# A change to a kernel

A Trainium2 kernel in raw Bass. Each change is traced through the code before it is run; then its result is given, and at the end why.

## The inputs

From the reference program:

~~~python
D_MODEL = 1024
BATCH = 1
SEQ = 256
DEPTH = 2
D_MIX = D_MODEL
D_CONV = D_MIX // 4
D_LRU = D_MIX // 4
D_ATTN = D_MIX // 2
CONV_KERNEL = 31
LRU_HEADS = 4
LRU_HEAD_DIM = D_LRU // LRU_HEADS
LRU_CONV = 4
LRU_C = 8.0
HEAD_DIM = 64
N_Q_HEADS = D_ATTN // HEAD_DIM
N_KV_HEADS = 2
GQA_REP = N_Q_HEADS // N_KV_HEADS
KV_DIM = N_KV_HEADS * HEAD_DIM
WINDOW = 128
BLOCK = 128
REL_BUCKETS = 32
REL_MAX_DIST = 128
D_FF = 2816
ALPHA = (2.0 * DEPTH) ** 0.25
BETA = (8.0 * DEPTH) ** -0.25
LN_EPS = 1e-5
D_IN = 2 * D_CONV + 2 * D_LRU + D_ATTN + 2 * KV_DIM
DEPTH_2 = 1
GRID_W = 64
CTX_LEN = 256
ATT_HEADS = 8
ATT_KV_HEADS = 2
ATT_GROUPS = ATT_HEADS // ATT_KV_HEADS
ATT_DIM = ATT_HEADS * HEAD_DIM
KV_DIM_2 = ATT_KV_HEADS * HEAD_DIM
ROPE_BASE = 10000.0
ATT_SCALE = HEAD_DIM ** -0.5
NEG_INF = -1e30
RWKV_HEADS = 8
RWKV_DIM = RWKV_HEADS * HEAD_DIM
DECAY_LORA = 64
ICL_LORA = 64
GATE_LORA = 128
GN_EPS = 64e-5
N_EXPERTS = 32
TOP_K = 4
D_EXPERT = D_MODEL
SWIGLU_LIMIT = 7.0
def setup_inputs(seed=0):
    out = dict(first_inputs(seed))
    for name, value in second_inputs(seed + 1).items():
        if name != "x":
            out[name + "_2"] = value
    return out
def setup_inputs(seed=0):
    import zlib
    import numpy as np
    out = dict(_drawn_inputs(seed))
    spreads = {}
    factors = {'conv_dw_b': 3.121,
     'conv_ln_b': 4.797,
     'lru_ba': 6.479,
     'lru_bx': 8.0,
     'attn_sinks': 8.0,
     'g_post_ffn_2': 4.015,
     'att_sinks_2': 8.0,
     'w2_f_2': 3.088,
     'ln_x_b_2': 3.653,
     'b_router_2': 2.857,
     'b_gate_up_2': 8.0,
     'b_down_2': 8.0}
    for name, (base, spread) in spreads.items():
        noise = np.random.default_rng([zlib.crc32(name.encode()), seed]).standard_normal(out[name].shape)
        drawn = base * np.exp(spread * noise) if base else spread * noise
        out[name] = jnp.asarray(drawn.astype(out[name].dtype))
    for name, factor in factors.items():
        out[name] = (out[name] * factor).astype(out[name].dtype)
    return out
~~~

## The kernel

This version passes the check below. Parts that the changes do not touch are left out, as marked.

~~~python
from contextlib import ExitStack
import math
import numpy as np
import concourse.bass as bass
from concourse import mybir
F32 = mybir.dt.float32
BF16 = mybir.dt.bfloat16
I32 = mybir.dt.int32
ALU = mybir.AluOpType
ACT = mybir.ActivationFunctionType
AX = mybir.AxisListType
P = 128
T = 256
D = 1024
KD = D // P
LAYERS = 2
F = 2816
FCH = F // 256
TAPS, LTAPS = 31, 4
HEADS = 8
BLK = 2048
RING = 6
ALPHA = (2.0 * LAYERS) ** 0.25
LN_EPS = 1e-5
RMS_EPS = 1e-6
GN_EPS = 64e-5
NEG = -1e30
EXPERTS = 32
CAP = 64
PASSES = T // CAP
EXTRA = 16
CH = 64
NSEQ = 2
ZT = 37
FFN_BLOCKS = 3 * FCH
IN_BLOCKS = 7
OUT_BLOCKS = 4
LAYER_BLOCKS = 2 * FFN_BLOCKS + IN_BLOCKS + OUT_BLOCKS
ADA_BLOCKS = 24
PROJ_BLOCKS = 19
UP_BLOCKS = 4
EXPERT_BLOCKS = 12
ADA0 = LAYERS * LAYER_BLOCKS
PROJ0 = ADA0 + ADA_BLOCKS
UP0 = PROJ0 + PROJ_BLOCKS
OUT0 = UP0 + UP_BLOCKS
MOE0 = OUT0 + OUT_BLOCKS
BLOCKS = MOE0 + EXPERTS * EXPERT_BLOCKS
def layout(entries):
    at, out = 0, {}
    for name, n in entries:
        out[name] = (at, n)
        at += n
    return out, at
VEC, NVEC = layout(
# ... lines 56 to 65 left out
CON, NCON = layout([("ident", P), ("ones_d", P), ("ones_c", P), ("heads_mean", P),
# ... lines 67 to 70 left out
def steps(*names):
    return {name: n + 1 for n, name in enumerate(names)}
def constants():
    def bucket(d):
        if d < 16:
            return d
        v = np.float32(np.log(np.float32(d) / np.float32(16))) / np.float32(math.log(8.0)) * np.float32(16)
        return min(16 + int(v), 31)
    c = np.zeros((P, NCON), np.float32)
    def put(name, a):
        at, n = CON[name]
        c[:a.shape[0], at:at + n] = a.reshape(a.shape[0], n)
# ... lines 83 to 86 left out
    same = (i[:, None] // 64) == (i[None, :] // 64)
# ... lines 88 to 116 left out
        both = np.concatenate([strict, incl], 1) * 1.0
# ... lines 118 to 128 left out
def bass_two_blocks(nc, weights, vectors, consts, x_t, ctx_t, moe_bias, out, stop=99):
    ctx = ExitStack()
    with ctx:
        def sb(name, shape, dt=F32):
            return ctx.enter_context(nc.sbuf_tensor(name, shape, dt))
        def sem(name):
            return ctx.enter_context(nc.semaphore(name))
        ps = ctx.enter_context(nc.psum_tensor("ps", [P, 8, 512], F32))
        ring = sb("ring", [P, RING, BLK])
        vec = sb("vec", [P, NVEC])
        con = sb("con", [P, NCON])
        X = sb("X", [P, KD, T])
        EPS2 = sb("EPS2", [P, 4])
        arena = sb("arena", [P, 30868])
        rel_scratch = nc.dram_tensor("rel_scratch", [HEADS, P, 384], F32, kind="Internal").ap()
        def V(name, i=0, n=None):
            at, m = VEC[name]
            return vec[:, at + i:at + i + (1 if n is None else n)]
        def C(name):
            at, m = CON[name]
            return con[:, at:at + m]
        ident = C("ident")
        def area(start, *shape):
            n = int(np.prod(shape))
            a = arena[:, start:start + n]
            if len(shape) == 1:
                return a, start + n
            names = "abcd"[:len(shape)]
            return a.rearrange("p (" + " ".join(names) + ") -> p " + " ".join(names),
                               **{k: s for k, s in zip(names[1:], shape[1:])}), start + n
# ... lines 159 to 182 left out
        LT, o = area(o, 6, 2 * LAYERS)
        RV, o = area(o, 384)
        ZERO, o = area(o, 640)
        first_end = o
        zero16 = ZERO[:, :].bitcast(BF16)
        zl, zr = zero16[:, 0:P], zero16[:, P:P + 512]
        H, _ = area(0, KD, NSEQ, T)
        HSQ, _ = area(4096, KD, NSEQ, T)
        SH, _ = area(0, 15, NSEQ, T)
        ZR, _ = area(8192, 15, NSEQ, T + 2)
        G, _ = area(15932, 16, T)
# ... lines 194 to 200 left out
        assert o <= 24124
        SM, o = area(24124, 600)
        ADA = SM[:, 0:96].rearrange("p (c s) -> p c s", s=2)
        SILC = SM[:, 96:112].rearrange("p (k s) -> p k s", s=2)
        GS = SM[:, 112:128].rearrange("p (k s) -> p k s", s=2)
        GF = SM[:, 128:136]
        GP = SM[:, 136:144]
        GQ = SM[:, 144:152]
        PC = SM[:, 152:184].rearrange("p (t c) -> p t c", t=4)
        TOT = SM[:, 184:216].rearrange("p (t c) -> p t c", t=4)
        M4 = SM[:, 216:248].rearrange("p (h a) -> p h a", a=4)
        MX = SM[:, 248:256]
        ES2 = SM[:, 256:264]
        DN2 = SM[:, 264:272]
        TN = SM[:, 272:273]
# ... lines 216 to 219 left out
        KK, _ = area(8192, 4, 8 * CH)
        BF, _ = area(10240, 4, 8 * CH)
        LL, _ = area(12288, 4, 8 * CH)
# ... lines 223 to 227 left out
        AR, _ = area(20028, 4, 8, 2, CH)
        KF, _ = area(26260, 4, 8 * CH)
        VM, _ = area(28308, 8, 4, CH)
# ... lines 231 to 235 left out
        UU, _ = area(25748, 4, CH)
        STT, _ = area(26004, 4, CH)
        Y = SH[:, 0:4, 0, :]
        KS = SH[:, 8:12, 0, :]
        MG, _ = area(0, KD, T)
        MH, _ = area(2048, KD, T)
        EB0 = sb("EB", [P, 2, 4, CH])
        MTS, BKS, XZS, WWS, EBS = (MT0, MT1), (BK0, BK1), (XZ0, XZ1), (WW0, WW1), (EB0, EB1)
        RESET = sb("RESET", [P, 8, CH], BF16)
        YO, _ = area(20028, 4, T)
        YQ, _ = area(21052, 4, T)
        YB, _ = area(22076, 4, T)
        HT, _ = area(2048, 2, D)
        small, _ = area(4096, 256)
        LG = small[:, 0:64].rearrange("p (n e) -> p n e", n=2)
        MK = small[:, 64:128].rearrange("p (n e) -> p n e", n=2)
        EX = small[:, 128:192].rearrange("p (n e) -> p n e", n=2)
        RK = small[:, 192:256].rearrange("p (n e) -> p n e", n=2)
        TR, _ = area(4352, EXPERTS, EXPERTS)
        CM, _ = area(5376, EXPERTS, EXPERTS)
        CN, _ = area(6400, EXPERTS, EXPERTS)
        small2, _ = area(7424, 768)
        turns = EXPERTS + EXTRA + 1
        SLOT = small2[:, 0:2 * turns].rearrange("p (n e) -> p n e", n=2)
        GT = small2[:, 2 * turns:4 * turns].rearrange("p (n e) -> p n e", n=2)
        R2 = small2[:, 4 * turns:4 * turns + 6]
        SS = small2[:, 4 * turns + 6:4 * turns + 10]
        FLAG = small2[:, 4 * turns + 10:4 * turns + 11].bitcast(I32)
        WHO = small2[:, 4 * turns + 12:4 * turns + 12 + EXTRA].bitcast(I32)
        PICK = small2[:, 4 * turns + 40:5 * turns + 40]
        small3, _ = area(24724, 1024)
        PART = small3[:, 0:192].rearrange("p (n a) -> p n a", n=2)
        OVER = small3[:, 192:288].rearrange("p (a e) -> p a e", e=EXPERTS)
        TURN = small3[:, 288:384].rearrange("p (a e) -> p a e", e=EXPERTS)
        MORE = small3[:, 384:416]
        UPTO = small3[:, 416:448]
# ... lines 272 to 274 left out
        WHOF = small3[:, 832:848]
        SELJ, _ = area(17408, EXTRA, 96)
        PROD, _ = area(18944, EXTRA, 96)
        YT, _ = area(8192, 2, D)
        ON, _ = area(10240, 2, P)
        PTE, _ = area(10496, 2, P)
        XE, _ = area(11264, KD, P)
        AC, _ = area(13312, 2, 256)
        TG, _ = area(14336, 256)
        TU, _ = area(14592, 256)
        SGM, _ = area(14848, 256)
        AT_, _ = area(15360, 4, P)
        YBE, _ = area(16384, 512)
        BR, _ = area(17408, 3 * D)
# ... lines 289 to 293 left out
        SELG, SELD = SEa[:, 0:32].bitcast(BF16), SEa[:, 64:96].bitcast(BF16)
        XT, _ = area(26260, 2, D)
        GR, _ = area(28308, D)
        GB, _ = area(29332, KD, P)
        slot_loaded = [sem(f"slot_loaded{i}") for i in range(RING)]
        block_used = sem("block_used")
# ... lines 300 to 315 left out
        tile_done = sem("tile_done")
        glu_half, y_sum, y_all = sem("glu_half"), sem("y_sum"), sem("y_all")
        extra_ready = sem("extra_ready")
        lam_exp, rel_ready, rv_ready, rv_stored, bias_loaded = (sem(n) for n in ("lam_exp", "rel_ready", "rv_ready", "rv_stored", "bias_loaded"))
        dve_chain, act_chain = sem("dve_chain"), sem("act_chain")
        ctx_loaded = sem("ctx_loaded")
        z_copied = sem("z_copied")
# ... lines 323 to 339 left out
        PE_STEP = steps("h_ms", "rot_done", "vk_done", "kk_sum", "vm_done", "y_mean", "rb_sum", "gl_done",
             "y_var", "mix_ms", "f_ms", "lg_done", "pos_done")
        act_step = sem("act_step")
        ACT_STEP = steps("silc_ready", "h_sq", "h_std", "vk_copied", "kk_sq", "tanh_ready", "kk_std",
# ... lines 344 to 346 left out
        DVE_STEP = steps("pads_ready", "h_ready", "rot_read", "kk_raw", "kk_used", "rb_ready", "y_centred",
             "rw_ready", "mg_ready", "xm_ready", "f_ready", "gb_ready", "mask_ready", "lg_shift",
             "moe_ready", "y_ss", "y_final")
        block = ctx.enter_context(nc.Block())
        LB = [l * LAYER_BLOCKS for l in range(LAYERS)]
        @block.sync
        def _(sp):
            sp.dma_start(X[:, :, :], x_t).then_inc(x_loaded, 16)
            sp.dma_start(vec[:, :], vectors).then_inc(vec_loaded, 16)
            sp.dma_start(con[:, :], consts).then_inc(con_loaded, 16)
            for s in range(RING):
                sp.dma_start(ring[:, s, :], weights[s, :, :]).then_inc(slot_loaded[s], 16)
            nblk = BLOCKS if stop > 98 else {1: FFN_BLOCKS, 2: FFN_BLOCKS + 11, 3: 154, 4: 154+24}.get(stop, MOE0)
            rounds = nblk // RING
            with sp.Fori(1, rounds) as r:
                for s in range(RING):
                    sp.wait_ge(block_used, r * RING + (s - RING + 1))
                    sp.dma_start(ring[:, s, :], weights[r * RING + s, :, :]).then_inc(slot_loaded[s], 16)
            for b in range(rounds * RING, nblk):
                sp.wait_ge(block_used, b - RING + 1)
                sp.dma_start(ring[:, b % RING, :], weights[b, :, :]).then_inc(slot_loaded[b % RING], 16)
            if stop > 98:
                sp.wait_ge(extra_ready, 1)
                extra = sp.value_load(FLAG[0:1, 0:1], min_val=0, max_val=EXTRA - 1)
                with sp.If(extra > 0):
                    with sp.Fori(0, extra) as t:
                        who = sp.value_load(WHO[0:1, bass.ds(t, 1)], min_val=0, max_val=EXPERTS - 1)
                        for j in range(EXPERT_BLOCKS):
                            b = BLOCKS + j
                            sp.wait_ge(block_used, t * EXPERT_BLOCKS + (b - RING + 1))
                            sp.dma_start(ring[:, b % RING, :], weights[who * EXPERT_BLOCKS + (MOE0 + j), :, :]).then_inc(slot_loaded[b % RING], 16)
            sp.wait_ge(out_stored, 16)
        @block.gpsimd
        def _(pool):
            pool.wait_ge(rv_ready, 1)
            pool.dma_start(rel_scratch, RV[0:HEADS, :].unsqueeze(1).broadcast_to([HEADS, P, 384])).then_inc(rv_stored, 16)
            pool.wait_ge(rv_stored, 16)
            for h in range(HEADS):
                band = bass.AP(rel_scratch.tensor, h * P * 384 + 127, [[383, P], [1, 256]])
                own = bass.AP(rel_scratch.tensor, h * P * 384 + 127 + P, [[383, P], [1, P]])
                pool.dma_start(BT[:, h, 0, :], own).then_inc(bias_loaded, 16)
                pool.dma_start(BT[:, h, 1:3, :].rearrange("p a b -> p (a b)"), band).then_inc(bias_loaded, 16)
            if stop > 3:
                pool.wait_ge(x_ready, 6)
                pool.dma_start(H[:, :, 0, :], ctx_t).then_inc(ctx_loaded, 16)
            pool.wait_ge(x_ready, 6 if stop > 2 else [1, 2][stop - 1])
            if stop > 98:
                pool.wait_ge(dve_step, DVE_STEP["f_ready"])
                pool.dma_start(BR[0:96, :], moe_bias).then_inc(bias_in, 16)
                nc.gpsimd.memset(TR[:, :, :], 1.0).then_inc(tri_one, 1)
                pool.wait_ge(tri_one, 1)
                nc.gpsimd.affine_select(out=TR[:, :, :], in_=TR[:, :, :], compare_op=ALU.is_gt, fill=0.0, base=0,
                                        pattern=[[1, EXPERTS], [-1, EXPERTS]], channel_multiplier=0).then_inc(tri_ready, 1)
                pool.wait_ge(dve_step, DVE_STEP["y_final"])
                pool.dma_start(out, YT[:, :, :].rearrange("p n d -> p (n d)")).then_inc(out_stored, 16)
            if stop in (96, 97, 98):
                pool.wait_ge(dve_step, DVE_STEP["f_ready"])
            if stop < 99:
                pool.dma_start(out.rearrange("p (a b) -> p a b", b=T), X[:, :, :]).then_inc(out_stored, 16)
        @block.tensor
        def _(pe):
            mm = nc.tensor.matmul
            def loaded(b):
                if isinstance(b, int):
                    pe.wait_ge(slot_loaded[b % RING], 16 * (b // RING + 1))
            def W(b, k):
                return ring[:, b % RING, :].rearrange("p (k n) -> p k n", k=k)
            def ffn(n, base):
                def chunk_gate_up(slot, turns, J, buf):
                    for which in range(2):
                        s = (slot + which) % RING
                        pe.wait_ge(slot_loaded[s], turns[which])
                        if which == 0 and J is not None:
                            pe.wait_ge(hidden_ready, J)
                        w = ring[:, s, :].rearrange("p (k n) -> p k n", k=KD)
                        dst = ps[:, 4 + 2 * which + buf, :].rearrange("p (f t) -> p f t", f=2)
                        for f in range(2):
                            for k in range(KD):
                                last = mm(dst[:, f, :], w[:, k, f * P:(f + 1) * P], X[:, k, :],
                                          start=(k == 0), stop=(k == KD - 1))
                        last.then_inc(block_used, 1)
                def chunk_down(slot, turn, J1, buf):
                    pe.wait_ge(slot_loaded[slot % RING], turn)
                    pe.wait_ge(hidden_ready, J1 + 1)
                    w = ring[:, slot % RING, :].rearrange("p (f n) -> p f n", f=2)
                    for f in range(2):
                        for d in range(KD):
                            last = mm(acc8[:, d, :], w[:, f, d * P:(d + 1) * P], HF[:, buf, f, :],
                                      start=False, stop=False, skip_group_check=True)
                    last.then_inc(block_used, 1)
                for b in range(4):
                    mm(ps[:, b, :], zl, zr, start=True, stop=False, skip_group_check=True)
                J0 = n * FCH
                def turn(b):
                    return 16 * (b // RING + 1)
                chunk_gate_up(base, [turn(base), turn(base + 1)], J0 if n else None, J0 % 2)
                with pe.Fori(0, (FCH - 1) // 2) as i:
                    for h in range(2):
                        b = base + 2 + 3 * h
                        chunk_gate_up(b, [i * 16 + turn(b), i * 16 + turn(b + 1)], i * 2 + (J0 + 1 + h), (J0 + 1 + h) % 2)
                        chunk_down(b + 2, i * 16 + turn(b + 2), i * 2 + (J0 + 1 + h), (J0 + h) % 2)
                chunk_down(base + 2 + 3 * (FCH - 1), turn(base + 2 + 3 * (FCH - 1)), J0 + FCH, (J0 + FCH - 1) % 2)
            acc8 = ps[:, 0:4, :].rearrange("p b (a t) -> p (b a) t", a=2)
            def ln(m):
                pe.wait_ge(sum_ready, m + 1)
                for k in range(KD):
                    last = mm(ps[:, 4, 0:T], C("ones_d"), X[:, k, :], start=(k == 0), stop=(k == KD - 1))
                last.then_inc(mean_ready, 1)
                pe.wait_ge(squared, m + 1)
                for k in range(KD):
                    last = mm(ps[:, 5, 0:T], C("ones_d"), XS[:, k, :], start=(k == 0), stop=(k == KD - 1))
                last.then_inc(var_ready, 1)
                pe.wait_ge(x_ready, m + 1)
            def mixer(l):
                base = LB[l] + FFN_BLOCKS
                for b in range(IN_BLOCKS):
                    loaded(base + b)
                    if b >= 4:
                        pe.wait_ge(u_copied, l * IN_BLOCKS + b - 3)
                    w = W(base + b, KD)
                    dst = ps[:, 4 + b % 4, :].rearrange("p (f t) -> p f t", f=2)
                    for f in range(2):
                        for k in range(KD):
                            last = mm(dst[:, f, :], w[:, k, f * P:(f + 1) * P], X[:, k, :],
                                      start=(k == 0), stop=(k == KD - 1))
                    last.then_inc(block_used, 1)
                pe.wait_ge(u_copied, (l + 1) * IN_BLOCKS)
                for n in range(2):
                    last = nc.tensor.transpose(ps[:, 4, n * P:(n + 1) * P], U[:, 13, n * P:(n + 1) * P], ident)
# ... lines 476 to 488 left out
                        last = mm(ps[:, h % 4, lo:hi], U[g * 64:g * 64 + 64, 8 + t, n * P:(n + 1) * P],
                                  U[g * 64:g * 64 + 64, 12, 0:(n + 1) * P], start=True, stop=True)
                    last.then_inc(score_ready, 1)
                pe.wait_ge(prob_ready, l + 1)
                pe.wait_ge(vt_copied, l + 1)
                pe.wait_ge(lru_acts, l + 1)
                for q in range(6):
                    if q >= 4:
                        pe.wait_ge(pt_copied, l * 6 + q - 3)
                    for i in range(4):
# ... lines 499 to 506 left out
                        for j in range(n + 1):
                            last = mm(dst, VT[:, j, g * 64:g * 64 + 64], PT[:, h, n + j, :], start=(j == 0), stop=(j == n))
                last.then_inc(attn_ready, 1)
                pe.wait_ge(conv_ready, l + 1)
                for t in range(2):
                    last = mm(ps[:, 4, 0:T], C("ones_c"), CV[:, t, :], start=(t == 0), stop=(t == 1))
                last.then_inc(cmean_ready, 1)
# ... lines 514 to 517 left out
                pe.wait_ge(attn_copied, l + 1)
                pe.wait_ge(lru_done, l + 1)
                pe.wait_ge(conv_done, l + 1)
                base += IN_BLOCKS
                for b in range(OUT_BLOCKS):
                    loaded(base + b)
                    w = W(base + b, KD)
                    for f in range(2):
                        for k in range(KD):
                            last = mm(acc8[:, 2 * b + f, :], w[:, k, f * P:(f + 1) * P], YC[:, k, :],
                                      start=(k == 0), stop=(k == KD - 1))
                    last.then_inc(block_used, 1)
            def order(d):
                return list(range(8)) if d == 0 else [3, 2, 1, 0, 7, 6, 5, 4]
            def two(hp):
                return slice(hp * 64, hp * 64 + 64)
            def second():
                pe.wait_ge(act_step, ACT_STEP["silc_ready"])
                for b in range(ADA_BLOCKS):
                    loaded(ADA0 + b)
                    w = W(ADA0 + b, KD)
                    for f in range(2):
                        c = 2 * b + f
                        for k in range(KD):
                            last = mm(ps[:, 6, 2 * c:2 * c + 2], w[:, k, f * P:(f + 1) * P], SILC[:, k, :], start=(k == 0), stop=(k == KD - 1))
                    last.then_inc(block_used, 1)
                pe.wait_ge(act_step, ACT_STEP["h_sq"])
                for k in range(KD):
                    last = mm(ps[:, 7, :], C("ones_d"), HSQ[:, k, :, :].rearrange("p s t -> p (s t)"), start=(k == 0), stop=(k == KD - 1))
# ... lines 547 to 618 left out
                for d in range(2):
# ... lines 620 to 628 left out
                    for m in range(4):
                        Q = 4 * d + m
# ... lines 631 to 675 left out
                        for x, c in enumerate(pair):
                            i = 2 * m + x
                            B = d * 8 + i
                            MT, BK, XZ = MTS[x], BKS[x], XZS[x]
# ... lines 680 to 781 left out
                def gather(E1):
                    pe.wait_ge(onehot_ready, E1)
                    for k in range(KD):
                        for n in range(2):
                            last = mm(ps[:, 2 + k // 4, (k % 4) * P:(k % 4 + 1) * P], HT[:, n, k * P:(k + 1) * P], ON[:, n, :], start=(n == 0), stop=(n == 1))
                    last.then_inc(gather_done, 1)
                def combine(E):
                    pe.wait_ge(yb_ready, E + 1)
                    pe.wait_ge(comb_read, E * 2 + 1)
                    for n in range(2):
                        for half in range(2):
                            last = mm(ps[:, (6, 2)[n] + half, :], PTE[two(half), n, :], YBE[two(half), :], start=True, stop=True)
                        last.then_inc(comb_done, 1)
# ... lines 795 to 845 left out
            for l in range(LAYERS):
# ... lines 847 to 851 left out
                ln(3 * l + 1)
                if stop == 2:
                    return
                ffn(2 * l + 1, LB[l] + FFN_BLOCKS + IN_BLOCKS + OUT_BLOCKS)
                ln(3 * l + 2)
            if stop > 3:
                second()
# ... lines 859 to 861 left out
        def _(act):
            A = nc.scalar.activation
            def ffn(n, base):
                def silu(used, buf, prev):
                    act.wait_ge(block_used, used)
                    if prev is not None:
                        act.wait_ge(hidden_ready, prev + 1)
                    A(SG[:, buf, :, :].rearrange("p f t -> p (f t)"), ps[:, 4 + buf, :], ACT.Silu).then_inc(silu_ready, 1)
                J0 = n * FCH
                silu(base + 1, J0 % 2, J0 - 1 if n else None)
                with act.Fori(0, (FCH - 1) // 2) as i:
                    for h in range(2):
                        silu(i * 6 + (base + 3 + 3 * h), (J0 + 1 + h) % 2, i * 2 + (J0 + h))
            def ln(m):
                act.wait_ge(centred, m + 1)
                A(XS[:, :, :], X[:, :, :], ACT.Square).then_inc(squared, 1)
                act.wait_ge(var_ready, m + 1)
                A(ST[:, 0, 0:T], ps[:, 5, 0:T], ACT.Sqrt, bias=EPS2[:, 0:1]).then_inc(std_ready, 1)
            def mixer(l):
                for b in range(IN_BLOCKS):
                    act.wait_ge(block_used, LB[l] + FFN_BLOCKS + b + 1)
                    src = ps[:, 4 + b % 4, :].rearrange("p (f t) -> p f t", f=2)
                    if b == 1:
                        A(U[:, 2:4, :], src, ACT.Sigmoid).then_inc(u_copied, 1)
                    elif b == 2:
                        A(XB[:, :, LTAPS - 1:], src, ACT.Copy).then_inc(u_copied, 1)
                    else:
                        A(U[:, 2 * b:2 * b + 2, :], src, ACT.Copy).then_inc(u_copied, 1)
                act.wait_ge(vt_ready, l + 1)
                A(VT[:, :, :].rearrange("p a b -> p (a b)"), ps[:, 4, 0:2 * P], ACT.Copy).then_inc(vt_copied, 1)
                act.wait_ge(lru_gates, l + 1)
                for which, bias in ((0, "ba"), (1, "bx")):
                    for t in range(2):
                        last = A(LR[:, which, t, :], ps[:, 6 + which, t * T:(t + 1) * T], ACT.Sigmoid, bias=V(f"{bias}{l}", t))
                        last.then_inc(act_chain, 1)
                act.wait_ge(act_chain, l * 4 + 4)
                for t in range(2):
                    A(LR[:, 2, t, :], LR[:, 0, t, :], ACT.Exp, scale=LC[:, 2 * l + t:2 * l + t + 1])
                    last = A(LR[:, 3, t, :], LR[:, 0, t, :], ACT.Tanh, scale=LN_[:, 2 * l + t:2 * l + t + 1])
                A(LR[:, 7, :, :], U[:, 6:8, :], ACT.Gelu_apprx_tanh).then_inc(lru_acts, 1)
                act.wait_ge(score_shifted, l + 1)
                A(SC[:, :, :, :], SC[:, :, :, :], ACT.Exp)
                A(ES[:, :, :], ES[:, :, :], ACT.Exp).then_inc(exp_ready, 1)
                act.wait_ge(lru_m2, l + 1)
                A(LR[:, 4, :, :], LR[:, 3, :, :], ACT.Sqrt).then_inc(lru_mult, 1)
                for q in range(6):
                    act.wait_ge(pt_ready, l * 6 + q + 1)
                    A(PT[:, :, :, :].rearrange("p h a b -> p (h a b)")[:, q * 512:(q + 1) * 512], ps[:, 4 + q % 4, :],
                      ACT.Copy).then_inc(pt_copied, 1)
                act.wait_ge(attn_ready, l + 1)
                A(YC[:, 4:8, :].rearrange("p (b a) t -> p b (a t)", a=2), ps[:, 0:2, :], ACT.Copy).then_inc(attn_copied, 1)
                act.wait_ge(cc_ready, l + 1)
                A(CQ[:, :, :], CV[:, :, :], ACT.Square).then_inc(csq_ready, 1)
                act.wait_ge(cvar_ready, l + 1)
                A(ST[:, 1, 0:T], ps[:, 5, 0:T], ACT.Sqrt, bias=EPS2[:, 0:1]).then_inc(cstd_ready, 1)
                act.wait_ge(cnorm_ready, l + 1)
                for t in range(2):
                    last = A(YC[:, t, :], CV[:, t, :], ACT.Silu, scale=V(f"cln_g{l}", t), bias=V(f"cln_b{l}", t))
                last.then_inc(conv_done, 1)
            def second():
                act.wait_ge(x_ready, 6)
                A(SILC[:, :, :], V("c", 0, 16).rearrange("p (k s) -> p k s", s=2), ACT.Silu).then_inc(act_step, 1)
                act.wait_ge(ctx_loaded, 16)
                for s_, src in enumerate((H[:, :, 0, :], X[:, :, :])):
                    last = A(HSQ[:, :, s_, :], src, ACT.Square)
# ... lines 927 to 929 left out
                for c in range(ZT):
                    if c % 2 == 0:
                        act.wait_ge(tile_done, c // 2 + 1)
                    else:
                        act.wait_ge(block_used, PROJ0 + c // 2 + 1)
                    if c == 0:
                        act.wait_ge(dve_step, DVE_STEP["pads_ready"])
# ... lines 937 to 967 left out
                for d in range(2):
# ... lines 969 to 982 left out
                    for m in range(4):
                        Q = 4 * d + m
# ... lines 985 to 993 left out
                        for x in range(2):
                            B = 2 * Q + x
# ... lines 996 to 1014 left out
            def moe():
# ... lines 1016 to 1023 left out
                def tokens(E1):
                    act.wait_ge(gather_done, E1)
                    A(XE[:, :, :].rearrange("p k n -> p (k n)"), ps[:, 2:4, :].rearrange("p b n -> p (b n)"), ACT.Copy).then_inc(xe_ready, 1)
                act.sem_inc(yb_ready, 1)
                tokens(1)
                def expert(E, used):
                    for c in range(2):
# ... lines 1031 to 1033 left out
                        if c == 0:
                            act.wait_ge(pt_turned, E + 1)
                            A(PTE[:, :, :].rearrange("p n s -> p (n s)"), ps[:, 6, 0:2 * P], ACT.Copy).then_inc(pte_ready, 1)
                    tokens(E + 2)
                    act.wait_ge(act_turned, E + 1)
                    A(AT_[:, :, :].rearrange("p k n -> p (k n)"), ps[:, 4, :], ACT.Copy).then_inc(actt_ready, 1)
                    act.wait_ge(block_used, used + EXPERT_BLOCKS)
                    A(YBE[:, :], ps[:, 5, :], ACT.Copy).then_inc(yb_ready, 1)
                with act.Fori(0, EXPERTS) as E:
                    expert(E, E * EXPERT_BLOCKS + MOE0)
# ... lines 1044 to 1050 left out
                    last = A(SS[:, n:n + 1], SS[:, n:n + 1], ACT.Sqrt, bias=EPS2[:, 1:2], scale=1.0 / D)
                last.then_inc(act_step, 1)
            act.wait_ge(vec_loaded, 16)
            act.wait_ge(zero_ready, 1)
            A(LT[:, 0, :], V("lam", 0, 2 * LAYERS), ACT.Abs).then_inc(lam_abs, 1)
            act.wait_ge(lam_abs, 1)
            A(LT[:, 1, :], LT[:, 0, :], ACT.Exp, scale=-1.0).then_inc(lam_exp, 1)
            act.wait_ge(lam_exp, 1)
            for l in range(LAYERS):
# ... lines 1060 to 1064 left out
                ln(3 * l + 1)
                if stop == 2:
                    return
                ffn(2 * l + 1, LB[l] + FFN_BLOCKS + IN_BLOCKS + OUT_BLOCKS)
                ln(3 * l + 2)
            if stop > 3:
                second()
# ... lines 1072 to 1074 left out
        def _(dve):
            v = nc.vector
            chain = [0]
            def link(ins):
                chain[0] += 1
                ins.then_inc(dve_chain, 1)
                dve.wait_ge(dve_chain, chain[0])
            acc8 = ps[:, 0:4, :].rearrange("p b (a t) -> p (b a) t", a=2)
            def ffn(n, base):
                def hidden(J1, buf, used):
                    dve.wait_ge(silu_ready, J1)
                    dve.wait_ge(block_used, used)
                    v.tensor_tensor(HF[:, buf, :, :].rearrange("p f t -> p (f t)"), ps[:, 6 + buf, :],
                                    SG[:, buf, :, :].rearrange("p f t -> p (f t)"), ALU.mult).then_inc(hidden_ready, 1)
                J0 = n * FCH
                hidden(J0 + 1, J0 % 2, base + 2)
                with dve.Fori(0, (FCH - 1) // 2) as i:
                    for h in range(2):
                        hidden(i * 2 + (J0 + 2 + h), (J0 + 1 + h) % 2, i * 6 + (base + 4 + 3 * h))
            def ln(m, scale, used):
                dve.wait_ge(block_used, used)
                link(v.tensor_scalar(XS[:, :, :], acc8, scale, None, ALU.mult))
                v.scalar_tensor_tensor(out=X[:, :, :], in0=X[:, :, :], scalar=ALPHA, in1=XS[:, :, :],
                                       op0=ALU.mult, op1=ALU.add).then_inc(sum_ready, 1)
                dve.wait_ge(mean_ready, m + 1)
                link(v.tensor_copy(ST[:, 2, 0:T], ps[:, 4, 0:T]))
                v.tensor_tensor(X[:, :, :], X[:, :, :], ST[:, 2, 0:T].unsqueeze(1).broadcast_to([P, KD, T]),
                                ALU.subtract).then_inc(centred, 1)
                dve.wait_ge(std_ready, m + 1)
                link(v.reciprocal(ST[:, 3, 0:T], ST[:, 0, 0:T]))
                dve.wait_ge(squared, m + 1)
                link(v.tensor_tensor(X[:, :, :], X[:, :, :], ST[:, 3, 0:T].unsqueeze(1).broadcast_to([P, KD, T]), ALU.mult))
                for k in range(KD):
                    last = v.tensor_scalar(X[:, k, :], X[:, k, :], V("ln_g", m * KD + k), V("ln_b", m * KD + k), ALU.mult, ALU.add)
                last.then_inc(x_ready, 1)
# ... lines 1110 to 1174 left out
            def second():
                dve.wait_ge(x_ready, 6)
                v.memset(ZR[:, :, :, 0:1], 0.0)
                v.memset(ZR[:, :, :, T + 1:T + 2], 0.0).then_inc(dve_step, 1)
                link(v.memset(RESET[:, :, :], 1.0))
                v.memset(RESET[:, :, 0:1], 0.0)
                dve.wait_ge(block_used, ADA0 + ADA_BLOCKS)
                link(v.tensor_tensor(ADA[:, :, :], ps[:, 6, 0:96].rearrange("p (c s) -> p c s", s=2),
                                     V("b_ada", 0, 48).unsqueeze(2).broadcast_to([P, 48, 2]), ALU.add))
                for s_ in range(2):
                    link(v.scalar_tensor_tensor(out=GS[:, :, s_], in0=ADA[:, 8:16, s_], scalar=1.0, in1=V("g_pre_mix", 0, 8), op0=ALU.add, op1=ALU.mult))
                link(v.tensor_tensor(GP, ADA[:, 16:24, 1], V("g_post_mix", 0, 8), ALU.mult))
                link(v.scalar_tensor_tensor(out=GF, in0=ADA[:, 32:40, 1], scalar=1.0, in1=V("g_pre_ffn", 0, 8), op0=ALU.add, op1=ALU.mult))
                link(v.tensor_tensor(GQ, ADA[:, 40:48, 1], V("g_post_ffn", 0, 8), ALU.mult))
                dve.wait_ge(act_step, ACT_STEP["h_std"])
                link(v.reciprocal(RS[:, :, :], RS[:, :, :]))
                v.tensor_tensor(H[:, :, 0, :], H[:, :, 0, :], RS[:, 0, :].unsqueeze(1).broadcast_to([P, KD, T]), ALU.mult)
# ... lines 1192 to 1242 left out
                for d in range(2):
# ... lines 1244 to 1283 left out
                    def over(a):
                        return a.unsqueeze(1).broadcast_to([P, 4, CH])
                    chunks = list(range(8)) if d == 0 else [3, 2, 1, 0, 7, 6, 5, 4]
                    for m in range(4):
                        Q = 4 * d + m
                        def edge(n, x):
                            v.tensor_tensor(EBS[x][:, n % 2, :, :], MTS[x][:, :, 0, :], over(level[:, n, :]), ALU.mult).then_inc(e_ready, 1)
# ... lines 1291 to 1316 left out
                        for x in range(2):
                            i, c = 2 * m + x, chunks[2 * m + x]
                            B = 2 * Q + x
# ... lines 1320 to 1371 left out
            def YO_at(c):
                return SH[:, 0:4, 0, (c % 4) * CH:(c % 4 + 1) * CH]
            def moe():
# ... lines 1375 to 1416 left out
                def onehot(E):
                    for n in range(2):
                        last = v.tensor_scalar(ON[:, n, :], C("iota"), SLOT[:, n, bass.ds(E, 1)], None, ALU.is_equal)
                    last.then_inc(onehot_ready, 1)
                def select(dst, E, done):
                    v.tensor_copy(dst[0:96, :], PICK[0:96, bass.ds(E, 1)].broadcast_to([96, 64])).then_inc(done, 1)
                def add_expert(E, added):
                    for n in range(2):
                        dve.wait_ge(comb_done, E * 2 + (n + 1))
                        y = YT[:, n, :]
                        b = (6, 2)[n]
                        v.scalar_tensor_tensor(out=y, in0=ps[:, b:b + 2, :].rearrange("p b n -> p (b n)"), scalar=GT[:, n, bass.ds(E, 1)], in1=y,
                                               op0=ALU.mult, op1=ALU.add).then_inc(added, 1)
# ... lines 1430 to 1489 left out
                dve.sem_inc(dve_step, 1)
                dve.wait_ge(act_step, ACT_STEP["y_root"])
                link(v.reciprocal(SS[:, 2:4], SS[:, 0:2]))
                for n in range(2):
# ... lines 1494 to 1499 left out
            v.memset(YP[:, :, 0:TAPS - 1], 0.0)
            v.memset(XB[:, :, 0:LTAPS - 1], 0.0)
            v.memset(RV[0:HEADS, :], NEG)
            link(v.memset(ZERO[:, :], 0.0))
            dve.sem_inc(zero_ready, 1)
            dve.wait_ge(lam_exp, 1)
            link(v.tensor_scalar(LT[:, 2, :], LT[:, 1, :], 2.0, None, ALU.add))
# ... lines 1507 to 1520 left out
            for l in range(LAYERS):
                ffn(2 * l, LB[l])
                ln(3 * l, 0.5, LB[l] + FFN_BLOCKS)
                if stop == 1:
                    return
                mixer(l)
                ln(3 * l + 1, 1.0, LB[l] + FFN_BLOCKS + IN_BLOCKS + OUT_BLOCKS)
                if stop == 2:
                    return
                ffn(2 * l + 1, LB[l] + FFN_BLOCKS + IN_BLOCKS + OUT_BLOCKS)
                ln(3 * l + 2, 0.5, LB[l + 1] if l + 1 < LAYERS else ADA0)
            if stop > 3:
                second()
            if stop > 98:
                moe()
def _lay_out(inputs):
    f = {k: np.asarray(v) for k, v in inputs.items()}
    def cols(a):
        a = np.ascontiguousarray(a).reshape(-1, P)
        return a.T
    def rows(a):
        a = np.asarray(a).reshape(1, -1)
        return np.broadcast_to(a, (P, a.shape[1]))
    def top(a):
        z = np.zeros((P,) + a.shape[1:], a.dtype)
        z[:a.shape[0]] = a
        return z
    def by_k(w):
        k = w.shape[0] // P
        return w.reshape(k, P, w.shape[1]).transpose(1, 0, 2).reshape(P, -1)
    vec = np.zeros((P, NVEC), np.float32)
    def put(name, a):
        at, n = VEC[name]
        vec[:, at:at + n] = a
# ... lines 1555 to 1577 left out
    W = np.zeros((BLOCKS, P, BLK), np.float32)
    at = 0
    def cols_block(w, c):
        return by_k(w[:, c * 256:(c + 1) * 256])
# ... lines 1582 to 1637 left out
        at = MOE0 + e * EXPERT_BLOCKS
# ... lines 1639 to 1645 left out
def _program(nc, arrays, stop=99):
    args = {n: nc.dram_tensor(n, a.shape, mybir.dt.from_np(a.dtype), kind="ExternalInput").ap()
            for n, a in arrays.items()}
    out = nc.dram_tensor("out", (P, 2048), F32, kind="ExternalOutput").ap()
    bass_two_blocks(nc, args["weights"], args["vectors"], args["consts"], args["x_t"], args["ctx_t"],
                    args["moe_bias"], out, stop)
def kernel(**inputs):
    import concourse.bacc as _bacc
    from concourse.bass_utils import run_bass_kernel_spmd as _run
    arrays = _lay_out(inputs)
    nc = _bacc.Bacc("TRN2", target_bir_lowering=False, num_devices=1)
    _program(nc, arrays)
    r = _run(nc, [arrays], core_ids=[0])
    return r.results[0]["out"].reshape(P, 2, D).transpose(1, 0, 2).reshape(1, T, D)
~~~

## The check

Each version is built for the chip and then run in the instruction-level simulator with its race detector on. The run must end, and the outputs must be finite and agree with the reference within bounds. A version can fail by a data race, a semaphore race, a deadlock, NaN or inf, wrong values, a read of memory that it has not written, or a refusal by the build. The simulator fills memory that was never written with NaN and refuses most reads of bytes that still belong to an earlier tile.

## Change 1, to the kernel above

~~~diff
--- before.py
+++ after.py
@@ -35,8 +35,10 @@
 FFN_BLOCKS = 3 * FCH
 IN_BLOCKS = 7
 OUT_BLOCKS = 4
+ADA_BLOCKS = 24
+ADA_PART = 6
 LAYER_BLOCKS = 2 * FFN_BLOCKS + IN_BLOCKS + OUT_BLOCKS
-ADA_BLOCKS = 24
+TURN_BLOCKS = LAYER_BLOCKS + 2 * ADA_PART
 PROJ_BLOCKS = 19
 UP_BLOCKS = 4
 EXPERT_BLOCKS = 12
@@ -183,7 +185,10 @@
         LT, o = area(o, 6, 2 * LAYERS)
         RV, o = area(o, 384)
         ZERO, o = area(o, 640)
+        ADR, o = area(o, 6 * T)
+        ADT, o = area(o, 96)
         first_end = o
+        assert o <= 30868
         zero16 = ZERO[:, :].bitcast(BF16)
         zl, zr = zero16[:, 0:P], zero16[:, P:P + 512]
         H, _ = area(0, KD, NSEQ, T)
@@ -201,7 +206,6 @@
         assert o <= 24124
         SM, o = area(24124, 600)
         ADA = SM[:, 0:96].rearrange("p (c s) -> p c s", s=2)
-        SILC = SM[:, 96:112].rearrange("p (k s) -> p k s", s=2)
         GS = SM[:, 112:128].rearrange("p (k s) -> p k s", s=2)
         GF = SM[:, 128:136]
         GP = SM[:, 136:144]
@@ -241,6 +245,7 @@
         MH, _ = area(2048, KD, T)
         EB0 = sb("EB", [P, 2, 4, CH])
         MTS, BKS, XZS, WWS, EBS = (MT0, MT1), (BK0, BK1), (XZ0, XZ1), (WW0, WW1), (EB0, EB1)
+        SILP = EB0[:, :, :, :].rearrange("p s a b -> p (s a) b")
         RESET = sb("RESET", [P, 8, CH], BF16)
         YO, _ = area(20028, 4, T)
         YQ, _ = area(21052, 4, T)
@@ -316,6 +321,7 @@
         tile_done = sem("tile_done")
         glu_half, y_sum, y_all = sem("glu_half"), sem("y_sum"), sem("y_all")
         extra_ready = sem("extra_ready")
+        silp_zeroed, ada_copied, ada_turned, ada_kept = (sem(n) for n in ("silp_zeroed", "ada_copied", "ada_turned", "ada_kept"))
         lam_exp, rel_ready, rv_ready, rv_stored, bias_loaded = (sem(n) for n in ("lam_exp", "rel_ready", "rv_ready", "rv_stored", "bias_loaded"))
         dve_chain, act_chain = sem("dve_chain"), sem("act_chain")
         ctx_loaded = sem("ctx_loaded")
@@ -348,7 +354,17 @@
              "rw_ready", "mg_ready", "xm_ready", "f_ready", "gb_ready", "mask_ready", "lg_shift",
              "moe_ready", "y_ss", "y_final")
         block = ctx.enter_context(nc.Block())
-        LB = [l * LAYER_BLOCKS for l in range(LAYERS)]
+        LB = [l * TURN_BLOCKS for l in range(LAYERS)]
+        def stored(i):
+            l, j = divmod(i, TURN_BLOCKS)
+            if l >= LAYERS:
+                return i
+            first = FFN_BLOCKS + IN_BLOCKS
+            if j < first:
+                return l * LAYER_BLOCKS + j
+            if j < first + 2 * ADA_PART:
+                return ADA0 + l * 2 * ADA_PART + j - first
+            return l * LAYER_BLOCKS + j - 2 * ADA_PART
         @block.sync
         def _(sp):
             sp.dma_start(X[:, :, :], x_t).then_inc(x_loaded, 16)
@@ -356,9 +372,13 @@
             sp.dma_start(con[:, :], consts).then_inc(con_loaded, 16)
             for s in range(RING):
                 sp.dma_start(ring[:, s, :], weights[s, :, :]).then_inc(slot_loaded[s], 16)
-            nblk = BLOCKS if stop > 98 else {1: FFN_BLOCKS, 2: FFN_BLOCKS + 11, 3: 154, 4: 154+24}.get(stop, MOE0)
+            nblk = BLOCKS
             rounds = nblk // RING
-            with sp.Fori(1, rounds) as r:
+            ordered = -(-PROJ0 // RING)
+            for b in range(RING, ordered * RING):
+                sp.wait_ge(block_used, b - RING + 1)
+                sp.dma_start(ring[:, b % RING, :], weights[stored(b), :, :]).then_inc(slot_loaded[b % RING], 16)
+            with sp.Fori(ordered, rounds) as r:
                 for s in range(RING):
                     sp.wait_ge(block_used, r * RING + (s - RING + 1))
                     sp.dma_start(ring[:, s, :], weights[r * RING + s, :, :]).then_inc(slot_loaded[s], 16)
@@ -457,6 +477,20 @@
                     last = mm(ps[:, 5, 0:T], C("ones_d"), XS[:, k, :], start=(k == 0), stop=(k == KD - 1))
                 last.then_inc(var_ready, 1)
                 pe.wait_ge(x_ready, m + 1)
+            def ada_rows(q, bank):
+                base = LB[q // 2] + FFN_BLOCKS + IN_BLOCKS + (q % 2) * ADA_PART
+                if q == 0:
+                    pe.wait_ge(act_step, ACT_STEP["silc_ready"])
+                for some, place in ((range(4), 0), (range(4, 6), 2 * (q % 2))):
+                    for i in some:
+                        loaded(base + i)
+                    for k in range(KD):
+                        for i in some:
+                            g = i % 4 + place
+                            last = mm(ps[32 * g:32 * g + 32, bank, (i // 4) * T:(i // 4 + 1) * T], SILP[:, k, 0:32], W(base + i, KD)[:, k, :],
+                                      start=(k == 0), stop=(k == KD - 1))
+                            if k == KD - 1:
+                                last.then_inc(block_used, 1)
             def mixer(l):
                 base = LB[l] + FFN_BLOCKS
                 for b in range(IN_BLOCKS):
@@ -489,9 +523,11 @@
                         last = mm(ps[:, h % 4, lo:hi], U[g * 64:g * 64 + 64, 8 + t, n * P:(n + 1) * P],
                                   U[g * 64:g * 64 + 64, 12, 0:(n + 1) * P], start=True, stop=True)
                     last.then_inc(score_ready, 1)
+                ada_rows(2 * l, 5)
                 pe.wait_ge(prob_ready, l + 1)
                 pe.wait_ge(vt_copied, l + 1)
                 pe.wait_ge(lru_acts, l + 1)
+                pe.wait_ge(ada_copied, 2 * l + 1)
                 for q in range(6):
                     if q >= 4:
                         pe.wait_ge(pt_copied, l * 6 + q - 3)
@@ -507,6 +543,18 @@
                         for j in range(n + 1):
                             last = mm(dst, VT[:, j, g * 64:g * 64 + 64], PT[:, h, n + j, :], start=(j == 0), stop=(j == n))
                 last.then_inc(attn_ready, 1)
+                ada_rows(2 * l + 1, 6)
+                if l == LAYERS - 1:
+                    pe.wait_ge(ada_copied, 2 * LAYERS)
+                    for q in range(2 * LAYERS):
+                        for i in range(ADA_PART):
+                            g, at = (i, q * T) if i < 4 else (2 * (q % 2) + i - 4, 4 * T + (q // 2) * T)
+                            for f in range(2):
+                                c = 2 * (q * ADA_PART + i) + f
+                                rows32 = slice(32 * g, 32 * g + 32)
+                                last = mm(ps[:, 7, 2 * c:2 * c + 2], ADR[rows32, at + f * P:at + (f + 1) * P], ident[rows32, 32 * g:32 * g + 2],
+                                          start=True, stop=True)
+                    last.then_inc(ada_turned, 1)
                 pe.wait_ge(conv_ready, l + 1)
                 for t in range(2):
                     last = mm(ps[:, 4, 0:T], C("ones_c"), CV[:, t, :], start=(t == 0), stop=(t == 1))
@@ -518,7 +566,7 @@
                 pe.wait_ge(attn_copied, l + 1)
                 pe.wait_ge(lru_done, l + 1)
                 pe.wait_ge(conv_done, l + 1)
-                base += IN_BLOCKS
+                base += IN_BLOCKS + 2 * ADA_PART
                 for b in range(OUT_BLOCKS):
                     loaded(base + b)
                     w = W(base + b, KD)
@@ -532,15 +580,6 @@
             def two(hp):
                 return slice(hp * 64, hp * 64 + 64)
             def second():
-                pe.wait_ge(act_step, ACT_STEP["silc_ready"])
-                for b in range(ADA_BLOCKS):
-                    loaded(ADA0 + b)
-                    w = W(ADA0 + b, KD)
-                    for f in range(2):
-                        c = 2 * b + f
-                        for k in range(KD):
-                            last = mm(ps[:, 6, 2 * c:2 * c + 2], w[:, k, f * P:(f + 1) * P], SILC[:, k, :], start=(k == 0), stop=(k == KD - 1))
-                    last.then_inc(block_used, 1)
                 pe.wait_ge(act_step, ACT_STEP["h_sq"])
                 for k in range(KD):
                     last = mm(ps[:, 7, :], C("ones_d"), HSQ[:, k, :, :].rearrange("p s t -> p (s t)"), start=(k == 0), stop=(k == KD - 1))
@@ -852,7 +891,7 @@
                 ln(3 * l + 1)
                 if stop == 2:
                     return
-                ffn(2 * l + 1, LB[l] + FFN_BLOCKS + IN_BLOCKS + OUT_BLOCKS)
+                ffn(2 * l + 1, LB[l] + FFN_BLOCKS + IN_BLOCKS + 2 * ADA_PART + OUT_BLOCKS)
                 ln(3 * l + 2)
             if stop > 3:
                 second()
@@ -877,6 +916,12 @@
                 A(XS[:, :, :], X[:, :, :], ACT.Square).then_inc(squared, 1)
                 act.wait_ge(var_ready, m + 1)
                 A(ST[:, 0, 0:T], ps[:, 5, 0:T], ACT.Sqrt, bias=EPS2[:, 0:1]).then_inc(std_ready, 1)
+            def keep_ada(q, bank):
+                act.wait_ge(block_used, LB[q // 2] + FFN_BLOCKS + IN_BLOCKS + (q % 2 + 1) * ADA_PART)
+                A(ADR[:, q * T:(q + 1) * T], ps[:, bank, 0:T], ACT.Copy)
+                half = slice(64 * (q % 2), 64 * (q % 2) + 64)
+                at = 4 * T + (q // 2) * T
+                A(ADR[half, at:at + T], ps[half, bank, T:2 * T], ACT.Copy).then_inc(ada_copied, 1)
             def mixer(l):
                 for b in range(IN_BLOCKS):
                     act.wait_ge(block_used, LB[l] + FFN_BLOCKS + b + 1)
@@ -899,6 +944,7 @@
                     A(LR[:, 2, t, :], LR[:, 0, t, :], ACT.Exp, scale=LC[:, 2 * l + t:2 * l + t + 1])
                     last = A(LR[:, 3, t, :], LR[:, 0, t, :], ACT.Tanh, scale=LN_[:, 2 * l + t:2 * l + t + 1])
                 A(LR[:, 7, :, :], U[:, 6:8, :], ACT.Gelu_apprx_tanh).then_inc(lru_acts, 1)
+                keep_ada(2 * l, 5)
                 act.wait_ge(score_shifted, l + 1)
                 A(SC[:, :, :, :], SC[:, :, :, :], ACT.Exp)
                 A(ES[:, :, :], ES[:, :, :], ACT.Exp).then_inc(exp_ready, 1)
@@ -910,6 +956,10 @@
                       ACT.Copy).then_inc(pt_copied, 1)
                 act.wait_ge(attn_ready, l + 1)
                 A(YC[:, 4:8, :].rearrange("p (b a) t -> p b (a t)", a=2), ps[:, 0:2, :], ACT.Copy).then_inc(attn_copied, 1)
+                keep_ada(2 * l + 1, 6)
+                if l == LAYERS - 1:
+                    act.wait_ge(ada_turned, 1)
+                    A(ADT[:, :], ps[:, 7, 0:96], ACT.Copy).then_inc(ada_kept, 1)
                 act.wait_ge(cc_ready, l + 1)
                 A(CQ[:, :, :], CV[:, :, :], ACT.Square).then_inc(csq_ready, 1)
                 act.wait_ge(cvar_ready, l + 1)
@@ -920,7 +970,6 @@
                 last.then_inc(conv_done, 1)
             def second():
                 act.wait_ge(x_ready, 6)
-                A(SILC[:, :, :], V("c", 0, 16).rearrange("p (k s) -> p k s", s=2), ACT.Silu).then_inc(act_step, 1)
                 act.wait_ge(ctx_loaded, 16)
                 for s_, src in enumerate((H[:, :, 0, :], X[:, :, :])):
                     last = A(HSQ[:, :, s_, :], src, ACT.Square)
@@ -1051,6 +1100,8 @@
                     last = A(SS[:, n:n + 1], SS[:, n:n + 1], ACT.Sqrt, bias=EPS2[:, 1:2], scale=1.0 / D)
                 last.then_inc(act_step, 1)
             act.wait_ge(vec_loaded, 16)
+            act.wait_ge(silp_zeroed, 1)
+            A(SILP[:, :, 0:2], V("c", 0, 16).rearrange("p (k s) -> p k s", s=2), ACT.Silu).then_inc(act_step, 1)
             act.wait_ge(zero_ready, 1)
             A(LT[:, 0, :], V("lam", 0, 2 * LAYERS), ACT.Abs).then_inc(lam_abs, 1)
             act.wait_ge(lam_abs, 1)
@@ -1065,7 +1116,7 @@
                 ln(3 * l + 1)
                 if stop == 2:
                     return
-                ffn(2 * l + 1, LB[l] + FFN_BLOCKS + IN_BLOCKS + OUT_BLOCKS)
+                ffn(2 * l + 1, LB[l] + FFN_BLOCKS + IN_BLOCKS + 2 * ADA_PART + OUT_BLOCKS)
                 ln(3 * l + 2)
             if stop > 3:
                 second()
@@ -1178,8 +1229,8 @@
                 v.memset(ZR[:, :, :, T + 1:T + 2], 0.0).then_inc(dve_step, 1)
                 link(v.memset(RESET[:, :, :], 1.0))
                 v.memset(RESET[:, :, 0:1], 0.0)
-                dve.wait_ge(block_used, ADA0 + ADA_BLOCKS)
-                link(v.tensor_tensor(ADA[:, :, :], ps[:, 6, 0:96].rearrange("p (c s) -> p c s", s=2),
+                dve.wait_ge(ada_kept, 1)
+                link(v.tensor_tensor(ADA[:, :, :], ADT[:, :].rearrange("p (c s) -> p c s", s=2),
                                      V("b_ada", 0, 48).unsqueeze(2).broadcast_to([P, 48, 2]), ALU.add))
                 for s_ in range(2):
                     link(v.scalar_tensor_tensor(out=GS[:, :, s_], in0=ADA[:, 8:16, s_], scalar=1.0, in1=V("g_pre_mix", 0, 8), op0=ALU.add, op1=ALU.mult))
@@ -1500,6 +1551,7 @@
             v.memset(YP[:, :, 0:TAPS - 1], 0.0)
             v.memset(XB[:, :, 0:LTAPS - 1], 0.0)
             v.memset(RV[0:HEADS, :], NEG)
+            v.memset(SILP[:, :, 0:32], 0.0).then_inc(silp_zeroed, 1)
             link(v.memset(ZERO[:, :], 0.0))
             dve.sem_inc(zero_ready, 1)
             dve.wait_ge(lam_exp, 1)
@@ -1524,11 +1576,11 @@
                 if stop == 1:
                     return
                 mixer(l)
-                ln(3 * l + 1, 1.0, LB[l] + FFN_BLOCKS + IN_BLOCKS + OUT_BLOCKS)
+                ln(3 * l + 1, 1.0, LB[l] + FFN_BLOCKS + IN_BLOCKS + 2 * ADA_PART + OUT_BLOCKS)
                 if stop == 2:
                     return
-                ffn(2 * l + 1, LB[l] + FFN_BLOCKS + IN_BLOCKS + OUT_BLOCKS)
-                ln(3 * l + 2, 0.5, LB[l + 1] if l + 1 < LAYERS else ADA0)
+                ffn(2 * l + 1, LB[l] + FFN_BLOCKS + IN_BLOCKS + 2 * ADA_PART + OUT_BLOCKS)
+                ln(3 * l + 2, 0.5, LB[l + 1] if l + 1 < LAYERS else PROJ0)
             if stop > 3:
                 second()
             if stop > 98:
~~~

### Trace

1. Hunks in order.
- Constants: `ADA_BLOCKS` moves up, `ADA_PART = 6`, `TURN_BLOCKS = LAYER_BLOCKS + 12`.
- Arena: `ADR` (1536 floats) and `ADT` (96) after `ZERO`, with a new assert. `SILC` goes; `SILP` is a view of `EB0`.
- Four semaphores: silp_zeroed, ada_copied, ada_turned, ada_kept. `LB` uses `TURN_BLOCKS`; `stored(i)` maps issue order to DRAM order.
- SP: a python loop over blocks 6 to `ordered * RING`, then the Fori.
- PE: `ada_rows` into bank 5 and bank 6, a turn into bank 7, shifted bases, loop in `second` removed.
- ACT: `keep_ada`, copy to `ADT`, Silu moved to the start.
- DVE: memset of `SILP`, wait on ada_kept, `ADA` from `ADT`, shifted counts.

2. Block arithmetic. FCH = 11, FFN_BLOCKS = 33, LAYER_BLOCKS = 66+7+4 = 77, ADA0 = 154, PROJ0 = 178. TURN_BLOCKS = 89 and 2*89 = 178, so everything from PROJ0 on keeps its number. stored(39) = 39; stored(40) = 154; stored(51) = 165; stored(52) = 40; stored(88) = 76; stored(89) = 77; stored(129) = 77+40-... needs care: i = 129 has l = 1, j = 40, giving 154+12+0 = 166. stored(141), j = 52, gives 77+40 = 117. stored(177) = 153. Every block is issued once and in use order.

3. SP loop. `ordered` = ceil(178/6) = 30, so blocks 6 to 179 are unrolled; 178 and 179 have l = 2 and `return i`. BLOCKS = 589, rounds = 98, and the Fori covers 180 to 587. Block b waits block_used >= b-5, so block b-6 is released before its slot is written. Slot turns b//6+1 match `loaded`.

4. Can `ada_rows` starve the ring? It wants base..base+3 before releasing any. Block base+3 loads at block_used >= base-2, which holds because base blocks were released before. Blocks base+4 and base+5 load at base-1 and base. Six slots suffice. Releases come at k = 7 in order i = 0,1,2,3, then 4,5, so block_used still counts a prefix.

5. Other counts. Layer 0: in-projection 33..39, ADA 40..51, out 52..55, second ffn 56..88, next layer 89. DVE `ln` waits 33, then 33+7+12+4 = 56, then LB[1] = 89; layer 1 ends at PROJ0 = 178. PE, ACT and DVE all pass the same ffn base. PE mixer uses `base += IN_BLOCKS + 2 * ADA_PART` = 52. ACT keep_ada waits 46 and 52. These agree.

6. SILP ownership. `v.memset(SILP[:, :, 0:32], 0.0).then_inc(silp_zeroed, 1)`; ACT waits vec_loaded and silp_zeroed, writes columns 0:2 and increments act_step to 1. PE waits `silc_ready` = 1 at q = 0. Columns 2..31 are zero, not unwritten. The next printed writer of the bytes is `edge` on EBS in `second`, after DVE has waited ada_kept, which follows all SILP readers. Could act_step be miscounted now? Silu is still its first increment and h_sq still its second.

7. Row products. lhsT is SILP[:, k, 0:32], [128, 32]; rhs is W(...)[:, k, :], [128, 256]; the output is 32 partitions by 256 fp32. Starts at 0/32/64/96 are the column tile positions named by the Trainium skill's TensorE page. First pass: i = 0..3 go to quadrants 0..3, columns 0:256. Four groups are open at once in one bank; does one start clear another's written bits? The PSUM page gives the zero region as bank x written quadrants, and the quadrants differ. The second pass starts in columns 256:512 of quadrants 0,1 (or 2,3), after the first groups ended; bits clear but data stays. Whether the group check sees quadrants is not stated; that stays a small doubt, since the calls carry no `skip_group_check`.

8. Bank 5 use at q = 2l. Its in-projection data was read, by `pe.wait_ge(u_copied, (l + 1) * IN_BLOCKS)`. The printed score lines use `h % 4`, VT uses bank 4, gates 6 and 7; lines 476 to 488 are left out. ACT reads bank 5 after block_used 46 (l = 0), and PE reuses it for PT at q = 1 only after `pe.wait_ge(ada_copied, 2 * l + 1)`, values 1 and 3.

9. Bank 6 at q = 2l+1. The PT turn used it at q = 2, copied by ACT; the wait before the PT readers is in omitted lines, so it is not judged from there. PE then writes banks 4, 5 and 0..3, not bank 6. Next bank-6 write is the ffn, behind conv_done, which ACT raises after keep_ada in its strict FIFO.

10. Contents of `ADR`. Full copy of 256 columns for i = 0..3 at q*T. For i = 4,5 at q = 1: `place` = 2, quadrants 2 and 3, half = 64:128, at = 4T. q = 2 uses half 0:64 at 5T. The reader takes g = 2*(q%2)+i-4 and at = 4T+(q//2)T: same bytes. Nothing unwritten is read. The largest offset is 6T = 1536.

11. Turn. out[m, n] = sum over p in quadrant g of ADR[p, at+f*128+m] * ident[p, 32g+n] = ADR[32g+n, ...], n = 0,1: the two sequences. c = 2*(6q+i)+f is the former 2b+f, and c = 47 ends at column 96. PE waits ada_copied 4, ACT waits ada_turned, copies, raises ada_kept. No cycle: ACT raises the fourth ada_copied before it waits.

12. Is bank 7 safe in that turn? Consecutive matmuls i = 0..3 use row tiles 0, 32, 64, 96 and all write the same bank, two columns each. The PSUM page warns that different row tiles must not write one bank x quadrant together, with silently wrong sums at 1-2 columns on silicon. Both accesses are on one engine queue, write disjoint columns, and the TensorE page says matmuls start and end in program order; a simulator working by queue order produces the right sums. Whether its detector models row tiles is not stated. This is the weightiest remaining risk.

13. Deadlock around the moved ACT work. keep_ada(2l) sits before score_shifted; PE reaches `ada_rows` right after the scores, which ACT had to await anyway through score_shifted. PE then waits prob_ready; ACT goes on after block_used. No loop closes.

14. Moved read in `second`. DVE reads ADT after ada_kept. ADT sits after first-phase buffers; before DVE gets there, printed writers are the context DMA into 0..2048 and beyond in H, HSQ at 4096..8192, and ZR pads under 15932. ADT's exact offset is in omitted lines; the first-phase buffers add to well above those, and the size is asserted at 30868. The removed PE wait on silc_ready leaves `h_sq`, which is later on ACT. PE's bank-7 write there follows x_ready 6, after all DVE hidden reads.

15. Weighing. Numbering, slots, contents and waits all close. The riskiest new access is the four row tiles into bank 7; disjoint columns and in-order matmuls close it for values, though not for the chip rule. Second come the interleaved groups by quadrant. A pass is forecast, with real doubt on a bank-conflict report.

Verdict before the run: it passes the check (chance of passing: 66 in 100).

### Result

The version failed with a data race.

~~~text
PsumBankConflict: PSUM bank conflict (core 0): PE WRITE(ps) and the earlier PE WRITE(ps) both use PSUM bank 7, partitions 0-31, and nothing orders them: the earlier instruction is PE instruction #2287 and engine PE is only synchronized with PE instructions through #2285. PSUM collision: two Tensor Engine matmuls from different row tiles (stationary operands at SBUF partitions 0 and 32, tiling mode 32x128) write the same PSUM bank quadrant (partitions 0-127 and 0-127) without ordering. The PE array runs different row tiles of one tiling mode concurrently; on trn2 this is NRT error 1004 (PSUM_COLLISION) at 4 or more fp32 columns per matmul and silently wrong sums at 1-2 columns.
Prior Instruction I-2009 :  PE Matmult out=[dt.float32@ps_set+3586:[[4096, 128], [1, 2]]] in=[dt.float32@con_set:[[3680, 32], [1, 2]], dt.float32@arena_set+29258:[[30868, 32], [1, 128]]] start_tensor_calc=True stop_tensor_calc=True tile_size=(32, 128) tile_position=(0, 0) 
Current Instruction I-2010 :  PE Matmult out=[dt.float32@ps_set+3588:[[4096, 128], [1, 2]]] in=[dt.float32@con_set+117792:[[3680, 32], [1, 2]], dt.float32@arena_set+1016906:[[30868, 32], [1, 128]]] start_tensor_calc=True stop_tensor_calc=True tile_size=(32, 128) tile_position=(32, 0) 
~~~

## Trying a fix

Step 12 names it. Bank 7 starts at 3584, so 3586 is c = 1, from `rows32` at partition 0, and 3588 is c = 2, from partition 32. The repair must give all turns one row tile; contracting over all 128 written `ADR` partitions does that, with `ident` still selecting the row.

~~~diff
--- before.py
+++ after.py
@@ -552,6 +552,5 @@
                             for f in range(2):
                                 c = 2 * (q * ADA_PART + i) + f
-                                rows32 = slice(32 * g, 32 * g + 32)
-                                last = mm(ps[:, 7, 2 * c:2 * c + 2], ADR[rows32, at + f * P:at + (f + 1) * P], ident[rows32, 32 * g:32 * g + 2],
+                                last = mm(ps[:, 7, 2 * c:2 * c + 2], ADR[:, at + f * P:at + (f + 1) * P], ident[:, 32 * g:32 * g + 2],
                                           start=True, stop=True)
                     last.then_inc(ada_turned, 1)
~~~

Both operands now start at partition 0 for every turn, so no second row tile exists. Every `ADR` partition is written before `ada_copied` reaches 4: four quadrants by the first copies, both halves by even and odd q. The extra products are finite values times zero. Counts and space stay the same. The remaining risk is a later fault hidden behind this one, such as an overlap with an arena tile in left-out lines; it looks small. Chance of passing: 87 in 100.

The patched version passed the check.

The run confirms that full-partition turns remove the conflict and that no later fault stood behind it; the patched version was not run on a chip. The patch cures the fault: all 48 products use one row tile, and no wait is added. One row tile is not the only repair that the rule allows, as the try's "must" suggests: different row tiles may also write different banks, or be ordered by a wait. It gives up only the 32-row contraction and the overlap of row tiles that it allowed. The row-product placement, `ADR` and `ADT` stay as the change made them.

## Why change 1 failed

The deciding rule is in the message and on the Trainium skill's PSUM page: matmuls from different row tiles of one tiling mode must not write one bank quadrant unordered, even at disjoint columns. Before the change, the loop in `second` contracted each product over all 128 partitions, so it had one row tile. A chip would be harmed too: these matmuls write two columns each, where sums come out silently wrong.

The trace in hindsight. Step 12 found the exact place and the rule, then closed it with "Both accesses are on one engine queue, write disjoint columns" and in-order starts and ends. That took queue order to keep row tiles apart. The TensorE page describes differing row tiles as overlapping, with starts about 4 ns apart, so `rows32` with a fixed bank 7 was enough to decide. Step 15 left the chip rule unmet and still forecast a pass.

The printed `combine` shows the contrast: its `two(half)` row tiles go to `(6, 2)[n] + half`, a different bank for each half. Step 7's doubt about interleaved groups in `ada_rows` was not the fault; those contract over 128 partitions and differ only in column tile, and the patched version keeps them and passes. The block arithmetic of steps 2, 3 and 5 holds.

To carry over. When an added matmul slices its operands to fewer than 128 partitions, list the start partition and the output bank of consecutive matmuls. Two different row tiles of one tiling mode in one bank quadrant with nothing but queue order between them are a conflict, even at disjoint columns.
